# A change to a kernel

A Trainium2 kernel in raw Bass. Each change is traced through the code before it is run; then its result is given, and at the end why.

## The inputs

From the reference program:

~~~python
D_MODEL = 1024
BATCH = 1
SEQ = 1024
DEPTH = 1
HEAD_DIM = 64
ATTN_GROUPS = ((128, 1), (512, 4), (2048, 16))
HEADS_PER_GROUP = 4
N_ATTN_HEADS = HEADS_PER_GROUP * len(ATTN_GROUPS)
ATTN_WIDTH = N_ATTN_HEADS * HEAD_DIM
ATTN_OUT_WIDTH = HEADS_PER_GROUP * HEAD_DIM
LRU_WIDTH = D_MODEL
LRU_BLOCKS = 16
LRU_BLOCK_WIDTH = LRU_WIDTH // LRU_BLOCKS
LRU_C = 8.0
CONV_WIDTH = 4
N_EXPERTS = 16
CAPACITY_FACTOR = 2
EXPERT_FF = 2 * D_MODEL
ROPE_THETA = 10000.0
NORM_EPS = 1e-6
NEG_INF = -1e30
IN_WIDTH = 3 * ATTN_WIDTH + 2 * LRU_WIDTH + 2 * D_MODEL
IN_SPLITS = (ATTN_WIDTH, 2 * ATTN_WIDTH, 3 * ATTN_WIDTH, 3 * ATTN_WIDTH + LRU_WIDTH,
             3 * ATTN_WIDTH + 2 * LRU_WIDTH, 3 * ATTN_WIDTH + 2 * LRU_WIDTH + D_MODEL)
kernel_name = 'hybrid_dilated_attn_rglru_ec_moe_block'
~~~

The reference program's inputs, by name, type and shape:

~~~text
x: float32 [1, 1024, 1024]
c: float32 [1, 1024]
positions: int32 [1, 1024]
w_ada: float32 [1, 1024, 6144]
b_ada: float32 [1, 6144]
norm1_w: float32 [1, 1024]
w_in: float32 [1, 1024, 6400]
q_norm_w: float32 [1, 12, 64]
k_norm_w: float32 [1, 12, 64]
conv_w: float32 [1, 4, 1, 1024]
conv_b: float32 [1, 1024]
lru_w_a: float32 [1, 2, 16, 64, 64]
lru_b_a: float32 [1, 2, 1024]
lru_w_x: float32 [1, 2, 16, 64, 64]
lru_b_x: float32 [1, 2, 1024]
lru_lambda: float32 [1, 2, 1024]
w_attn_branch: float32 [1, 256, 1024]
w_lru_branch: float32 [1, 1024, 1024]
w_out: float32 [1, 1024, 1024]
norm2_w: float32 [1, 1024]
w_router: float32 [1, 1024, 16]
w_gate: float32 [1, 16, 1024, 2048]
w_up: float32 [1, 16, 1024, 2048]
w_down: float32 [1, 16, 2048, 1024]
~~~

## The kernel

This version passes the check below. Parts that the changes do not touch are left out, as marked.

~~~python
from contextlib import ExitStack
import numpy as np
import concourse.bass as bass
from concourse import mybir
P = 128
F32 = mybir.dt.float32
F32R = mybir.dt.float32r
I32 = mybir.dt.int32
U32 = mybir.dt.uint32
ALU = mybir.AluOpType
ACT = mybir.ActivationFunctionType
AX = mybir.AxisListType
D = 1024
T = 1024
KC = D // P
TT = T // P
HALF = 512
HD = 64
GROUPS = 3
ROWS = 32
# ... lines 21 to 29 left out
RAW = 3
# ... lines 31 to 41 left out
C_EPS = C_ONE + 1
# ... lines 43 to 54 left out
C_GROUP = C_ROW0 + TT
C_SLOT = C_GROUP + E
# ... lines 57 to 108 left out
class Build:
# ... lines 110 to 114 left out
        self.items = {}
        counts = {"ada": 0, "split": 0, "pe": 0}
        self.freed_by = []
        for kind, n, reader in self.plan:
# ... lines 119 to 134 left out
        self.split_ready = self.sem("split_ready")
        self.pair_done = self.sem("pair_done")
# ... lines 137 to 141 left out
        self.hi = self.sb("hi_ring", [P, 2, D], F32R, ctx)
        self.lo = self.sb("lo_ring", [P, 2, D], F32R, ctx)
# ... lines 144 to 147 left out
    def sem(self, name):
        return self.ctx.enter_context(self.nc.semaphore(name))
# ... lines 150 to 162 left out
        if kind in ("v", "ga", "gl"):
# ... lines 164 to 172 left out
        if kind in ("lru", "vv"):
# ... lines 174 to 177 left out
    def fetch_count(self, sp, total):
        while self.issued < total:
            u = self.issued
            k, m, _ = self.plan[u]
            if u >= RAW:
                group, count = self.freed_by[u - RAW]
# ... lines 184 to 208 left out
        if kind in ("lru", "vv"):
# ... lines 210 to 213 left out
    def shaped(self, ring, kind, slot):
        if kind == "v":
            return ring[:, slot, :].rearrange("p (c n) -> p c n", c=4)
        if kind in ("lru", "vv"):
            return ring[:, slot, :].rearrange("p (c n) -> p c n", c=2)
        if kind == "out":
            return ring[:, slot, :]
        return ring[:, slot, :].rearrange("p (c n) -> p c n", c=KC)
    def split_high(self, act, kind, n, i):
        k = self.items[(kind, n)] + i
        if (kind, n) == ("vv", 2):
            n = 0
        self.arrived(act, kind, n)
        if k >= 2:
            act.wait_ge(self.pair_done, k - 1)
        self.nc.scalar.activation(self.shaped(self.hi, kind, k % 2), self.item(kind, n, i),
                                  ACT.Copy).then_inc(self.hi_ready, 1)
    def split_low(self, dve, kind, n, i):
        k = self.items[(kind, n)] + i
        if (kind, n) == ("vv", 2):
            n = 0
        dve.wait_ge(self.hi_ready, k + 1)
        self.nc.vector.tensor_tensor(self.shaped(self.lo, kind, k % 2), self.item(kind, n, i),
                                     self.shaped(self.hi, kind, k % 2).bitcast(F32),
                                     ALU.subtract).then_inc(self.split_ready, 1)
    def project(self, out2, kind, n, i, moving_hi, moving_lo, halves=(0, 1)):
        k = self.items[(kind, n)] + i
        self.nc.tensor.wait_ge(self.split_ready, k + 1)
        whi, wlo = (self.shaped(r, kind, k % 2) for r in (self.hi, self.lo))
        for half in halves:
            cols = slice(half * HALF, (half + 1) * HALF)
            for c in range(KC):
                for w, a in ((whi, moving_hi), (whi, moving_lo), (wlo, moving_hi)):
                    last = self.nc.tensor.matmul(out2[:, cols], w[:, c, :], a[:, c, cols],
                                                 start=(c == 0 and w is whi and a is moving_hi),
                                                 stop=(c == KC - 1 and w is wlo))
        if 1 in halves:
            last.then_inc(self.pair_done, 1)
        return last
FIRST_COLS, LATER_COLS = slice(0, P), slice(P, T)
class Chain:
    def __init__(self, eng, sem, n=0):
        self.eng, self.sem, self.n = eng, sem, n
# ... lines 257 to 260 left out
def out_high(b, act, g, n):
    b.arrived(act, "out", n)
    b.nc.scalar.activation(g.h_hi[:, 2 * n:2 * n + 2, :], b.unit("out", n), ACT.Copy).then_inc(b.out_hi, 1)
def out_low(b, dve, g, n, parts=(0, 1)):
    dve.wait_ge(b.out_hi, n + 1)
    if len(parts) == 2:
        b.nc.vector.tensor_tensor(g.h_lo[:, 2 * n:2 * n + 2, :], b.unit("out", n),
                                  g.h_hi[:, 2 * n:2 * n + 2, :].bitcast(F32), ALU.subtract).then_inc(b.out_read, 1)
# ... lines 269 to 292 left out
        at = 2 * ada_columns(u) + i
        last = b.nc.tensor.matmul(ps_mod[:, at:at + 1], acc[:, u % 2, i * P:(i + 1) * P],
                                  ones_col, start=True, stop=True)
    last.then_inc(acc_free, 1)
def stage_front(b, g):
# ... lines 298 to 303 left out
    with ExitStack() as ctx:
# ... lines 305 to 309 left out
        v_ps, v_read, link, mod_ready = b.sem("v_ps"), b.sem("v_read"), b.sem("dve_link"), b.sem("mod_ready")
# ... lines 311 to 317 left out
        h_hi, h_lo, pool_link = b.sem("h_hi"), b.sem("h_lo"), b.sem("pool_link")
# ... lines 319 to 372 left out
        def _(act):
# ... lines 374 to 388 left out
            for t in range(TT):
# ... lines 390 to 394 left out
                nc.scalar.activation(std[:, t:t + 1], ss[:, t:t + 1], ACT.Sqrt, scale=1.0 / D,
                                     bias=const[:, C_EPS:C_EPS + 1]).then_inc(x_std, 1)
            for i in range(2):
                b.split_high(act, "qk", 0, i)
            for t in range(TT // 2, TT):
# ... lines 400 to 402 left out
                for dst, c in ((xt_six[:, 4:6, tile], 0), (xt_two[:, :, tile], 2)):
                    nc.scalar.activation(dst, bank[:, c:c + 2, :], ACT.Copy).then_inc(xt_read_act, 1)
            act.wait_ge(xt_read, dve_reads(TT - 1))
            act.wait_ge(xt_read_act, act_reads(TT - 1))
            for c in range(KC):
                if c == KC - 2:
                    act.wait_ge(folded, 256)
                    act.wait_ge(h_lo, 2)
                    nc.scalar.activation(sin[:, :], angle[:, :], ACT.Sin, scale=const[:, C_SIGN:C_SIGN + 1]).then_inc(trig, 1)
                    nc.scalar.activation(cos[:, :], angle[:, :], ACT.Abs).then_inc(trig, 1)
                    act.wait_ge(trig, 2)
                    nc.scalar.activation(cos[:, :], cos[:, :], ACT.Sin, scale=-1.0,
                                         bias=const[:, C_PI2:C_PI2 + 1]).then_inc(trig, 1)
                act.wait_ge(mod1_ready, c // 2 + 1)
                nc.scalar.activation(g.h_hi[:, c, :], x_t(c), ACT.Identity, scale=mod[:, 8 + c:9 + c],
                                     bias=mod[:, c:c + 1]).then_inc(h_hi, 1)
            b.split_high(act, "qk", 1, 0)
            for j in range(n_qk):
                act.wait_ge(b.pair_done, item(j) + 1)
# ... lines 422 to 427 left out
                nc.scalar.activation(raw_qk[:, j % 2, :], proj_out(j), ACT.Identity,
                                     scale=par_a[:, w:w + 1]).then_inc(sq_ready, 1)
                if j == 0:
                    for at in (0, ROWS):
                        nc.scalar.activation(head_rows[at:at + ROWS, :, :],
                                             const[at:at + ROWS, C_ID + at:C_ID + at + n_heads].unsqueeze(2).to_broadcast(
                                                 [ROWS, n_heads, HD]), ACT.Copy).then_inc(rstd_hi, 1)
                    nc.scalar.activation(head_rows[2 * ROWS:P, :, :],
                                         const[2 * ROWS:P, C_ID:C_ID + n_heads].unsqueeze(2).to_broadcast(
                                             [P - 2 * ROWS, n_heads, HD]), ACT.Copy).then_inc(rstd_hi, 1)
                    nc.scalar.activation(r_split[2 * ROWS:P, :],
                                         const[2 * ROWS:P, C_ID:C_ID + 1].to_broadcast([P - 2 * ROWS, T]),
                                         ACT.Copy).then_inc(rstd_hi, 1)
# ... lines 441 to 450 left out
            def v0_out(t):
                act.wait_ge(v_ps, t + 1)
                nc.scalar.activation(g.v0[:, t, :], ps_a[:, t % 4, 0:UNIT], ACT.Copy).then_inc(v_read, 1)
# ... lines 454 to 458 left out
            for h in range(2):
                nc.scalar.activation(rstd[:, halves[h]], ps_s[ROWS * h:ROWS * (h + 1), h, :], ACT.Sqrt,
                                     bias=const[0:ROWS, C_EPS:C_EPS + 1]).then_inc(std_ready, 1)
            for t in range(3, V0_TILES):
# ... lines 463 to 465 left out
                if t == lag - 4:
                    act.wait_ge(inverted, 1)
                    nc.scalar.activation(r_split[0:ROWS, :], rstd[:, :], ACT.Copy).then_inc(rstd_hi, 1)
            b.split_high(act, "vv", 0, 1)
            for i in range(2):
                b.split_high(act, "vv", 1, i)
            for t in range(4):
                act.wait_ge(v_ps, V0_TILES + t + 1)
# ... lines 474 to 479 stand in the diff
        @block.gpsimd
        def _(pool):
# ... lines 482 to 503 left out
        def _(dve):
# ... lines 505 to 538 left out
            def modulate(c):
                dve.wait_ge(h_hi, c + 1)
                chain(nc.vector.tensor_scalar(x_t(c), x_t(c), mod[:, 8 + c:9 + c], mod[:, c:c + 1], ALU.mult, ALU.add))
                nc.vector.tensor_tensor(g.h_lo[:, c, :], x_t(c), g.h_hi[:, c, :].bitcast(F32), ALU.subtract).then_inc(h_lo, 1)
# ... lines 543 to 589 left out
            for m in range(V0_TILES - lag):
                normalise(m)
                b.split_low(dve, "vv", 0, m)
            for k, (r, m, t) in enumerate(vv_steps):
                if V0_TILES - lag + k < n_spread:
                    normalise(V0_TILES - lag + k)
                if (r, m, t) in ((0, 0, 3), (0, 1, 3)):
                    b.split_low(dve, "vv", 1, m)
                if (r, m, t) in ((1, 2, 3), (1, 3, 3)):
# ... lines 599 to 604 stand in the diff
            nc.vector.scalar_tensor_tensor(out=mod[:, 32:40], in0=mod[:, 32:40], scalar=1.0,
                                           in1=par_a[:, A_N2:A_N2 + 8], op0=ALU.add,
                                           op1=ALU.mult).then_inc(mod_ready, 1)
        @block.tensor
        def _(pe):
# ... lines 610 to 656 left out
            def first_two(c):
                pe.wait_ge(h_lo, c + 1)
                for i in range(2):
                    k = item(i)
                    pe.wait_ge(b.split_ready, k + 1)
                    whi, wlo = (b.shaped(r, "qk", k % 2) for r in (b.hi, b.lo))
# ... lines 663 to 666 left out
                    if c == KC - 1:
                        last.then_inc(b.pair_done, 1)
# ... lines 669 to 707 left out
            for part in range(2):
                pe.wait_ge(b.split_ready, k + part + 1)
# ... lines 710 to 713 left out
            for t in range(V0_TILES):
# ... lines 715 to 718 left out
                if t == V0_TILES - 2:
# ... lines 720 to 722 left out
                    first_part.then_inc(b.pair_done, 1)
# ... lines 724 to 726 left out
                if t == V0_TILES - 1:
                    v0_part(t, 1)
                    pe.wait_ge(v_ps, V0_TILES)
                    pe.sem_inc(b.pair_done, 1)
# ... lines 731 to 735 left out
            for k, (r, m, t) in enumerate(vv_steps):
                if t == 0:
                    pe.wait_ge(b.split_ready, vv_item(m) + 1)
                first, final = m == (0, 2)[r], m == vv_last[r]
# ... lines 740 to 751 left out
                if final:
                    last.then_inc(v_ps, 1)
                    if t == 3 and r == 1:
                        pe.wait_ge(v_ps, V0_TILES + 4 * r + 4)
                        pe.sem_inc(b.pair_done, 1)
                elif t == 3 and (r, m) not in ((0, 2), (0, 3)):
                    last.then_inc(b.pair_done, 1)
# ... lines 759 to 761 left out
                    ada_sum(b, pe, {1: 21, 3: 22, 5: 23}[m], acc, g.acc_free, ps_mod, const[:, C_ONE:C_ONE + 1])
def stage_attention(b, g):
# ... lines 764 to 770 stand in the diff
        t_ps, t_read_act, t_read_dve = b.sem("t_ps"), b.sem("t_read_act"), b.sem("t_read_dve")
# ... lines 772 to 777 stand in the diff
        prob_t = [own_t[:, 0, :], own_t[:, 1, :], spare_t[:, 0, :], spare_t[:, 1, :]]
        own0 = b.sb("own0", [P, 2, 2, 2, TT], ctx=ctx)
# ... lines 780 to 783 left out
        ps_s, ps_e = g.ps_proj[:, 0:3, :], g.ps_proj[:, 3, :]
        ps_x, ps_y = (g.ps_proj[:, n:n + 2, :].rearrange("p a n -> p (a n)") for n in (0, 2))
# ... lines 786 to 791 stand in the diff
        row12, row0 = const[:, C_ROW12:C_ROW0], const[:, C_ROW0:C_GROUP]
        spread_bank = lambda h, n: (ps_t, ps_o)[n // 2][:, n % 2, :] if h else ps_e
        block = ctx.enter_context(nc.Block())
        def window(m):
            first, end = max(0, P * m - HD), min(T, P * m + P + HD)
            at = first - (P * m - HD)
# ... lines 798 to 802 left out
        def _(pe):
            def scores(k):
                h, m = steps[k]
                tile, keys1 = slice(m * P, (m + 1) * P), slice(m // 2 * WINDOW, (m // 2 + 1) * WINDOW)
                at, end, first, last_key = window(m)
# ... lines 808 to 813 left out
                score(0, 2, ps_s[:, 2, 0:P], tile).then_inc(s_ps, 1)
# ... lines 815 to 817 left out
                score(0, 1, ps_s[:, 0, WINDOW:HALF], keys1).then_inc(s_ps, 1)
                pe.wait_ge(s_ps, 3 * k + 1)
                score(1, 2, ps_s[:, 2, P:2 * P], tile).then_inc(s_ps, 1)
            def transpose(u):
# ... lines 822 to 826 left out
                for n, (at, _, _) in enumerate(blocks0(m)):
                    nc.tensor.transpose(ps_t[:, 0, n * P:(n + 1) * P], prob[:, u % SCORED, at:at + P], ident)
                for n in range(2, 5):
                    last = nc.tensor.transpose(flat_t[:, n * P:(n + 1) * P], prob[:, u % SCORED, n * P:(n + 1) * P], ident)
                last.then_inc(t_ps, 1)
            def values(k):
                h, m = steps[k]
# ... lines 834 to 854 stand in the diff
                nc.tensor.matmul(ps_e[:, WINDOW:WINDOW + P], to12, wide[:, 0, 0:P], start=True, stop=True).then_inc(made, 1)
            def join_spread(h, n):
                pe.wait_ge(fed, 3 * h + 3)
                if h:
# ... lines 859 to 864 stand in the diff
                for i in range(4):
                    for s in range(2):
                        at = s * TT + 4 * (n % 2) + i
                        last = nc.tensor.matmul(spread_bank(h, n)[HD * s:HD * (s + 1), i * P:(i + 1) * P],
                                                by[:, at:at + 1].to_broadcast([P, HD]), ident, start=True, stop=True)
                last.then_inc(made, 1)
            parts = [lambda: join_out(0), lambda: None, lambda: join_back(0)] + [lambda n=n: join_spread(0, n) for n in range(4)]
# ... lines 872 to 877 stand in the diff
                        values(k - 2)
                    transpose(2 * k - 1)
                if 0 <= k - JOIN_AT - 1 < len(parts):
# ... lines 881 to 894 stand in the diff
                h, m = steps[u // 2]
                at, end, _, _ = window(m)
                p = prob[:, u % SCORED, :]
                act.wait_ge(max0, u + 1)
                nc.scalar.activation(p[:, at:end], p[:, at:end], ACT.Exp, scale=-1.0, bias=own0[:, h, 0, u % 2, m:m + 1],
                                     accum_out=own0[:, h, 1, u % 2, m:m + 1])
                act.wait_ge(max12, u + 1)
                nc.scalar.activation(p[:, WINDOW:KEYS], p[:, WINDOW:KEYS], ACT.Exp, scale=-1.0,
                                     bias=own12[:, h, 0, u % 2, m:m + 1],
                                     accum_out=own12[:, h, 1, u % 2, m:m + 1]).then_inc(p_ready, 1)
            def evacuate(u):
                act.wait_ge(t_ps, u + 1)
# ... lines 907 to 912 stand in the diff
            for u in range(n_units):
                softmax(u)
# ... lines 915 to 926 stand in the diff
            def maximum(u):
                h, m = steps[u // 2]
                at, end, _, _ = window(m)
                p, s = prob[:, u % SCORED, :], u % 2
                dve.wait_ge(s_ps, 3 * (u // 2) + 3)
                if u >= SCORED:
                    dve.wait_ge(t_ps, u - SCORED + 1)
# ... lines 934 to 944 left out
                dve.sem_inc(s_read, 1)
# ... lines 946 to 949 left out
                nc.vector.tensor_copy(prob_t[u % 4][:, HALF:KEYS], flat_t[:, HALF:KEYS]).then_inc(t_read_dve, 1)
            def keep(k):
# ... lines 952 to 958 stand in the diff
            two = lambda ap: ap.rearrange("p (q r) -> p q r", q=2)
            def join_out(h):
# ... lines 961 to 964 left out
                dve.sem_inc(fed, 1)
            def join_gap(h):
# ... lines 967 to 977 left out
                dve.sem_inc(gap_ready, 1)
            def join_back(h):
# ... lines 980 to 992 left out
                dve.sem_inc(fed, 1)
            def join_scale(h):
# ... lines 995 to 1002 left out
                dve.sem_inc(fed, 1)
            def join_mix(h, n):
                dve.wait_ge(made, 6 * h + 3 + n)
                dve.wait_ge(o_read, TT * (h + 1))
# ... lines 1007 to 1010 left out
                part = out12(h)[:, cols]
                nc.vector.tensor_tensor(part, part, spread_bank(h, n), ALU.mult).then_inc(mixed, 1)
# ... lines 1013 to 1016 left out
            for k in range(len(steps) + 1):
# ... lines 1018 to 1022 left out
                    maximum(2 * k + 1)
                if k:
                    evacuate(2 * k - 1)
# ... lines 1026 to 1032 stand in the diff
                    parts[k - JOIN_AT - 1]()
            keep(len(steps) - 1)
            join_out(1)
# ... lines 1036 to 1043 stand in the diff
    dve.wait_ge(b.pair_done, b.items[("xy", j)] + 1)
    y = g.area[:, (8 + j % 2) * T:(9 + j % 2) * T]
    w = lambda tap: g.par_b[:, B_CW + KC * tap + j:B_CW + KC * tap + j + 1]
    link(b.nc.vector.tensor_scalar(y, x, w(2), g.par_b[:, B_CB + j:B_CB + j + 1], ALU.mult, ALU.add))
    for tap, dst, src in ((0, y[:, 2:T], x[:, 0:T - 2]), (1, y[:, 1:T], x[:, 0:T - 1]), (3, y[:, 0:T - 1], x[:, 1:T])):
        ins = b.nc.vector.scalar_tensor_tensor(out=dst, in0=src, scalar=w(tap), in1=dst, op0=ALU.mult, op1=ALU.add)
        if tap < 3:
            link(ins)
    ins.then_inc(g.conv_done, 1)
def stage_lru(b, g):
# ... lines 1054 to 1060 stand in the diff
        link_act = b.sem("lru_link_act")
        wg = lambda j: g.acc[:, j % 2, :].rearrange("p (w n) -> p w n", n=P)
        recur, inp, decay, root, xc = (g.area[:, 2 * n * T:2 * (n + 1) * T].rearrange("p (a n) -> p a n", a=2)
                                       for n in range(5))
        crossed = b.sb("crossed", [P, 2, T], ctx=ctx)
        block_rows = [slice(0, HD), slice(HD, P)]
        DECAY, INPUT = 0, 1
        small = b.sb("small", [P, 4, 16], ctx=ctx)
        c4, c2n, half_bias = b.sb("c4", [P, 16], ctx=ctx), b.sb("c2n", [P, 16], ctx=ctx), b.sb("hb", [P, 32], ctx=ctx)
        ps_x, ps_y = g.ps_proj[:, 0:2, :], g.ps_proj[:, 2:4, :]
        ps_ga, ps_gx = b.ps("ps_gate_a", [P, 2, HALF], ctx), b.ps("ps_gate_x", [P, 2, HALF], ctx)
        flat = lambda t: t[:, :, :].rearrange("p a n -> p (a n)")
# ... lines 1073 to 1075 left out
        F, B = 0, 1
# ... lines 1077 to 1098 left out
                    gate_weights(j + 1)
        @block.scalar
        def _(act):
# ... lines 1102 to 1108 stand in the diff
                nc.scalar.activation(recur[:, way, :], flat(ps_ga), ACT.Tanh, scale=0.5,
                                     bias=half_bias[:, k:k + 1]).then_inc(sem[tanh], 1)
                if j:
                    act.wait_ge(sem[last_read], j)
                nc.scalar.activation(inp[:, way, :], flat(ps_gx), ACT.Tanh, scale=0.5,
                                     bias=half_bias[:, 16 + k:17 + k]).then_inc(sem[tanh], 1)
# ... lines 1115 to 1127 stand in the diff
                    b.split_high(act, "xy", j + 2, i)
                elif j + 2 == KC:
                    b.split_high(act, "ga", 0, i)
                elif i == 0:
                    b.split_high(act, "gl", 0, 0)
            for j in range(KC):
# ... lines 1134 to 1137 left out
                if j + 1 == KC:
                    act.wait_ge(sem["lru_done"], KC - 1)
                    act.wait_ge(b.pair_done, b.items[("ga", 0)] + 1)
                    nc.scalar.activation(g.gate(0), flat(ps_x), ACT.Tanh, scale=0.5).then_inc(g.gate_tanh, 1)
                for way in (F, B):
                    nc.scalar.activation(root[:, way, :], root[:, way, :], ACT.Sqrt).then_inc(sem["sqrt"], 1)
# ... lines 1144 to 1146 left out
            act.wait_ge(b.pair_done, b.items[("ga", 0)] + 2)
            nc.scalar.activation(g.third_gate, flat(ps_y), ACT.Tanh, scale=0.5).then_inc(g.gate_tanh, 1)
        @block.vector
        def _(dve):
            link = g.dve_chain = Chain(dve, g.dve_chain.sem, g.dve_chain.n)
            def conv_of(j):
                if j >= 2:
                    dve.wait_ge(sem["lru_done"], j - 1)
                conv(b, g, dve, link, j, flat(ps_x))
            def before_root(j, way, tanh):
# ... lines 1157 to 1171 stand in the diff
            link(nc.vector.reciprocal(s, s))
            link(nc.vector.tensor_tensor(s, e, s, ALU.mult))
            link(nc.vector.tensor_tensor(s2, s, s, ALU.mult))
            link(nc.vector.tensor_scalar(q, s2, 1.0 / 17, None, ALU.mult))
            for n in (15, 13, 11, 9, 7, 5, 3):
                link(nc.vector.scalar_tensor_tensor(out=q, in0=q, scalar=1.0 / n, in1=s2, op0=ALU.add, op1=ALU.mult))
            link(nc.vector.scalar_tensor_tensor(out=q, in0=q, scalar=1.0, in1=s, op0=ALU.add, op1=ALU.mult))
            link(nc.vector.tensor_scalar(q, q, 2.0, None, ALU.mult))
            link(nc.vector.tensor_scalar(s, par[:, B_LAM:B_LAM + 16], -1.0, 0.0, ALU.mult, ALU.max))
            link(nc.vector.tensor_tensor(q, q, s, ALU.add))
            link(nc.vector.tensor_scalar(c4[:, :], q, -4.0, None, ALU.mult))
# ... lines 1183 to 1189 stand in the diff
                elif j + 2 == KC:
                    b.split_low(dve, "ga", 0, i)
                elif i == 0:
                    b.split_low(dve, "gl", 0, 0)
            for j in range(KC):
                if j + 1 < KC:
                    conv_of(j + 1)
                next_item(j, 0)
# ... lines 1198 to 1209 stand in the diff
                    b.split_low(dve, "gl", 0, 1)
                dve.wait_ge(sem["scan_f"], j + 1)
                link(nc.vector.tensor_tensor(h, h, inp[:, B, :], ALU.add))
                dve.wait_ge(sem["gelu_done"], j + 1)
                nc.vector.tensor_tensor(g.lru_t[:, j, :], g.lru_t[:, j, :], h, ALU.mult).then_inc(sem["lru_done"], 1)
        @block.tensor
        def _(pe):
# ... lines 1217 to 1225 left out
            def second_gate(chunks):
                k = b.items[("ga", 0)] + 1
                pe.wait_ge(b.split_ready, k + 1)
                whi, wlo = (b.shaped(ring, "ga", k % 2) for ring in (b.hi, b.lo))
                for c in chunks:
                    for h in range(2):
                        cols = slice(h * HALF, (h + 1) * HALF)
                        for m, (w, a) in enumerate(((whi, g.h_hi), (whi, g.h_lo), (wlo, g.h_hi))):
                            last = nc.tensor.matmul(ps_y[:, h, :], w[:, c, :], a[:, c, cols],
                                                    start=(c == 0 and m == 0), stop=(c == KC - 1 and m == 2))
                    if c == KC - 1:
                        last.then_inc(b.pair_done, 1)
# ... lines 1238 to 1251 stand in the diff
                pe.wait_ge(sem["tanh_f"], 2 * j + 2)
                gates(j, B, "gates_b")
            second_gate(range(2, KC))
            pe.wait_ge(g.gate_tanh, 1)
            b.project(flat(ps_x), "gl", 0, 0, g.h_hi, g.h_lo)
            pe.wait_ge(g.gate_tanh, 2)
            b.project(flat(ps_y), "gl", 0, 1, g.h_hi, g.h_lo, halves=(0,))
def merge_parts(b, g, ctx):
# ... lines 1260 to 1275 left out
    flat = lambda t: t[:, :, :].rearrange("p a n -> p (a n)")
# ... lines 1277 to 1286 left out
    def piece_free(eng, k):
        if k >= 2 and k % 2 == 0:
            eng.wait_ge(piece_done, k // 2)
        elif k >= 2:
            eng.wait_ge(b.pair_done, lru_item(k - 2) + 1)
    def leave(eng, step, banks, copy):
        o, h = steps[step]
        for n in banks:
            if n < 3:
                eng.wait_ge(step_ps, 3 * step + n + 1)
            else:
                eng.wait_ge(b.pair_done, lru_item(KC * step + KC - 1) + 1)
            copy(g.merged[:, 4 * o + n, h * HALF:(h + 1) * HALF], ps_b[:, n, :])
    def merge_sync(sp):
        b.fetch_count(sp, len(b.plan))
    def merge_scalar(act):
        copy = lambda dst, src: nc.scalar.activation(dst, src, ACT.Copy).then_inc(left_act, 1)
        def tanh(p):
            act.wait_ge(b.pair_done, item(p) + 1)
            if p >= 4:
                act.wait_ge(merged_done, 2 * (p // 4) - 1 + p % 2)
            for cols in (FIRST_COLS, LATER_COLS) if p == n_gates - 1 else (slice(0, T),):
                nc.scalar.activation(gate(p)[:, cols], gate_out(p)[:, cols], ACT.Tanh, scale=0.5).then_inc(gate_tanh, 1)
        for k in range(n_pieces):
# ... lines 1311 to 1315 left out
            nc.scalar.activation(piece_hi[:, k % 2, :], piece(k), ACT.Copy).then_inc(piece_hi_ready, 1)
            if k and k % KC == 0:
                leave(act, k // KC - 1, (0, 1), copy)
        def attn_high(n, h):
            if n == h == 0:
                act.wait_ge(b.pair_done, lru_item(n_pieces - 1) + 1)
            else:
                act.wait_ge(branch_ps, 2 * n + h)
            if h == 0:
                act.wait_ge(attn_in, 16 * (n + 1))
                nc.scalar.activation(wa_hi[:, :, :], w_attn[:, :, :], ACT.Copy).then_inc(attn_hi_ready, 1)
            nc.scalar.activation(piece_hi[:, :, :], attn_half(h), ACT.Copy).then_inc(attn_hi_ready, 1)
# ... lines 1328 to 1350 left out
    def merge_vector(dve):
# ... lines 1352 to 1367 left out
        def gated(c, cols=slice(0, T), part=0):
            p = 4 * (c // 2) + 2 + c % 2
            dve.wait_ge(gate_tanh, p + 1 + part)
# ... lines 1371 to 1379 left out
        def add(c, cols=slice(0, T), part=0):
            p = 4 * (c // 2) + c % 2
            dve.wait_ge(lru_gated, c + 1 + part)
# ... lines 1383 to 1434 left out
    def merge_tensor(pe):
        b.project(gate_out(3), *gate_of(3), g.h_hi, g.h_lo, halves=(1,))
        for k in range(n_pieces):
            step, c = divmod(k, KC)
            if k % 2 == 0:
                pe.wait_ge(b.split_ready, lru_item(k) + 1)
            pe.wait_ge(piece_lo_ready, k + 1)
            whi, wlo = (b.shaped(r, "lru", lru_item(k) % 2)[:, c % 2, :] for r in (b.hi, b.lo))
# ... lines 1443 to 1451 left out
            last.then_inc(piece_done if k % 2 == 0 else b.pair_done, 1)
# ... lines 1453 to 1480 left out
        pe.wait_ge(b.split_ready, k + 1)
        whi, wlo = (b.shaped(r, "gl", k % 2) for r in (b.hi, b.lo))
# ... lines 1483 to 1490 left out
        last.then_inc(b.pair_done, 1)
# ... lines 1492 to 1497 left out
def out_parts(b, g, ctx, out, h2_dram):
# ... lines 1499 to 1504 left out
    sem = {n: b.sem("out_" + n) for n in names}
# ... lines 1506 to 1513 left out
    part, group_sum = b.sb("router_part", [P, P], ctx=ctx), g.const[:, C_GROUP:C_SLOT]
# ... lines 1515 to 1569 left out
    def out_scalar(act):
        def row(r):
            act.wait_ge(sem["rows_ps"], ROW_ORDER.index(r) + 1)
            for h, bank in enumerate(row_banks(r)):
                nc.scalar.activation(rows(r)[:, h * HALF:(h + 1) * HALF], bank, ACT.Copy,
                                     scale=0.5 if r == 0 else 1.0).then_inc(sem["rows_ready"], 1)
# ... lines 1576 to 1606 left out
        for t in range(TT):
# ... lines 1608 to 1614 left out
            nc.scalar.activation(stat[:, t % 2, 1:2], stat[:, t % 2, 3:4], ACT.Sqrt, scale=1.0 / D,
                                 bias=stat[:, t % 2, 4:5]).then_inc(sem["std"], 1)
# ... lines 1617 to 1655 left out
        chain = g.dve_chain = Chain(dve, g.dve_chain.sem, g.dve_chain.n)
# ... lines 1657 to 1725 left out
        chain(nc.vector.scalar_tensor_tensor(out=picked_out, in0=ranks, scalar=slot, in1=token, op0=ALU.is_equal,
                                             op1=ALU.mult, accum_out=token_f[:, :]))
# ... lines 1728 to 1843 left out
TURNS = {2: 0, 4: 1, 7: 2, 8: "x", 9: 3}
# ... lines 1845 to 1857 left out
    kind, q = TILES[t]
# ... lines 1859 to 1865 left out
def stage_experts(b, g, out, h2_dram, before):
    nc, d = b.nc, b.dram
    with ExitStack() as ctx:
# ... lines 1869 to 1876 left out
        h_hi, h_lo = b.sb("moe_h_hi", [P, 4, 4, P], F32R, ctx), b.sb("moe_h_lo", [P, 4, 4, P], F32R, ctx)
# ... lines 1878 to 1900 left out
        at = {name: t for t, name in enumerate(TILES)}
# ... lines 1902 to 1933 left out
        def _(act):
# ... lines 1935 to 1940 left out
            def turn(count, what):
                src, hi, _ = turn_view(what)
# ... lines 1943 to 1957 left out
            def expert(e, first=False, last=False):
                turns = FIRST_TURNS if first else TURNS
                for t, (kind, q) in enumerate(TILES):
                    if first and t == CHOICE_AFTER:
                        sorted_lists()
                    if t in turns and not (last and turns[t] == "x"):
                        count = turns_before(e, turns[t], first) + 1
# ... lines 1965 to 1975 left out
        def _(dve):
# ... lines 1977 to 1983 left out
            def turn(count, what):
                src, hi, lo = turn_view(what)
# ... lines 1986 to 2000 left out
            def expert(e, last=False):
                for t, (kind, q) in enumerate(TILES):
                    if kind == "up":
                        hide(e, t, q)
                    if t in TURNS and not (last and TURNS[t] == "x"):
                        count = turns_before(e, TURNS[t]) + 1
# ... lines 2007 to 2119 left out
        def _(pe):
# ... lines 2121 to 2145 left out
            def split_ready(e, t, halves, first):
# ... lines 2147 to 2220 left out
        g.area = flat_tiles[:, ring_end:]
        g.h_hi, g.h_lo = b.sb("h_hi", [P, KC, T], F32R), b.sb("h_lo", [P, KC, T], F32R)
# ... lines 2223 to 2247 left out
            g.lru_t = b.sb("lru_t", [P, KC, T], ctx=mixer)
# ... lines 2249 to 2269 left out
~~~

## The check

Each version is built for the chip and then run in the instruction-level simulator with its race detector on. The run must end, and the outputs must be finite and agree with the reference within bounds. A version can fail by a data race, a semaphore race, a deadlock, NaN or inf, wrong values, a read of memory that it has not written, or a refusal by the build. The simulator fills memory that was never written with NaN and refuses most reads of bytes that still belong to an earlier tile.

## Change 1, to the kernel above

~~~diff
--- before.py
+++ after.py
@@ -474,6 +474,7 @@
                 nc.scalar.activation(g.v12[:, t, :], ps_a[:, t, :], ACT.Copy).then_inc(v_read, 1)
             for i in range(2):
                 b.split_high(act, "vv", 2, i)
+            b.split_high(act, "xy", 0, 0)
             for t in range(4):
                 act.wait_ge(v_ps, V0_TILES + 4 + t + 1)
                 nc.scalar.activation(g.v12[:, 4 + t, :], ps_a[:, t, :], ACT.Copy).then_inc(v_read, 1)
@@ -599,6 +600,7 @@
                     b.split_low(dve, "vv", 2, m - 2)
                 if (r, m, t) in ((0, 0, 1), (0, 2, 1), (1, 4, 1)):
                     ada_unit(b, dve, chain, {0: 21, 2: 22, 4: 23}[m], acc, g.acc_free, cact)
+            b.split_low(dve, "xy", 0, 0)
             dve.wait_ge(g.acc_free, 24)
             chain(nc.vector.tensor_tensor(mod[:, 16:48], ps_mod[:, 16:48], par_a[:, A_BADA + 16:A_BADA + 48],
                                           ALU.add))
@@ -764,7 +766,11 @@
     nc = b.nc
     steps = [(h, m) for h in range(2) for m in range(TT)]
     n_units = 2 * len(steps)
-    SCORED, JOIN_AT, SPLIT_AT = 3, TT, (5, 11)
+    SCORED, JOIN_AT = 3, TT
+    SPLIT_AT = {5: (0, 1), 19: (1, 0)}
+    FILL = [10, 8, 5, 5, 5, 5, 5, 5, 6, 6, 6, 6, 0, 8, 8, 8]
+    HALF_FILL = 3 * KC
+    LEAVE_AT = {14: 0, 15: 1, 23: 2}
     with ExitStack() as ctx:
         s_ps, s_read = b.sem("s_ps"), b.sem("s_read")
         max0, max12, p_ready = b.sem("max0_ready"), b.sem("max12_ready"), b.sem("p_ready")
@@ -772,6 +778,7 @@
         pv_done, o_read = b.sem("pv_done"), b.sem("o_read")
         fed, made, gap_ready, gap_exp = b.sem("join_fed"), b.sem("join_made"), b.sem("join_gap"), b.sem("join_exp")
         mixed = b.sem("join_mixed")
+        fill_done, fill_out = b.sem("fill_done"), b.sem("fill_out")
         prob = b.sb("prob", [P, SCORED, KEYS], ctx=ctx)
         own_t = b.sb("prob_t", [P, 2, KEYS], ctx=ctx)
         spare_t = b.raw[:, b.order[("xy", 2)] % RAW, 0:2 * KEYS].rearrange("p (s n) -> p s n", s=2)
@@ -786,6 +793,9 @@
         ps_t = b.ps("ps_t", [P, 2, HALF], ctx)
         ps_o = b.ps("ps_o", [P, 2, HALF], ctx)
         const = g.const
+        values_out = ps_o[:, 0, 0:2 * P]
+        fill_bank = lambda part: ps_e if part == 1 else ps_o[:, 1, :]
+        fill_place = lambda part: g.area[:, (6, 4)[part // 2] * T + part % 2 * HALF:(6, 4)[part // 2] * T + (part % 2 + 1) * HALF]
         flat_t = ps_t[:, :, :].rearrange("p a n -> p (a n)")
         ident = const[:, C_ID:C_ID + P]
         to0, to12 = const[:, C_TO0:C_TO12], const[:, C_TO12:C_ROW12]
@@ -834,21 +844,41 @@
                 heads = [slice((2 * h + s) * HD, (2 * h + s + 1) * HD) for s in range(2)]
                 pe.wait_ge(t_read_act, 2 * k + 2)
                 pe.wait_ge(t_read_dve, 2 * k + 2)
-                if k >= 2:
-                    pe.wait_ge(o_read, k - 1)
+                if k:
+                    pe.wait_ge(o_read, k)
                 tiles = [(g.v0[:, m + n, :], rows) for n, (_, *rows) in enumerate(blocks0(m))]
                 tiles += [(v, (0, P)) for v in (g.v12[:, 2 * (m // 2), :], g.v12[:, 2 * (m // 2) + 1, :], g.v12[:, m, UNIT:])]
                 for n, (v, (first, end)) in enumerate(tiles):
                     for s in range(2):
                         at = 0 if n < 2 else P
-                        last = nc.tensor.matmul(ps_o[HD * s:HD * (s + 1), k % 2, at:at + P], v[first:end, heads[s]],
+                        last = nc.tensor.matmul(values_out[HD * s:HD * (s + 1), at:at + P], v[first:end, heads[s]],
                                                 prob_t[(2 * k + s) % 4][first:end, n * P:(n + 1) * P],
                                                 start=n in (0, 2), stop=n in (1, 4))
                 last.then_inc(pv_done, 1)
+            def fill(first, count):
+                for i in range(first, first + count):
+                    part, at = divmod(i, HALF_FILL)
+                    k = b.items[("xy", 0)] + part // 2
+                    if at == 0:
+                        pe.wait_ge(b.split_ready, k + 1)
+                        if part >= 2:
+                            pe.wait_ge(fill_out, (1, 3)[part - 2])
+                    c, m = divmod(at, 3)
+                    whi, wlo = (b.shaped(r, "xy", k % 2) for r in (b.hi, b.lo))
+                    w, a = ((whi, g.h_hi), (whi, g.h_lo), (wlo, g.h_hi))[m]
+                    last = nc.tensor.matmul(fill_bank(part), w[:, c, :], a[:, c, part % 2 * HALF:(part % 2 + 1) * HALF],
+                                            start=(at == 0), stop=(at == HALF_FILL - 1))
+                    if at == HALF_FILL - 1:
+                        last.then_inc(fill_done, 1)
+                        if part % 2:
+                            pe.wait_ge(fill_done, part + 1)
+                            pe.sem_inc(b.pair_done, 1)
             def join_out(h):
                 pe.wait_ge(fed, 3 * h + 1)
                 if h:
                     pe.wait_ge(mixed, 4)
+                else:
+                    pe.wait_ge(fill_out, 2)
                 nc.tensor.matmul(ps_e[:, 0:WINDOW], to0, wide[:, 0, :], start=True, stop=True).then_inc(made, 1)
             def join_back(h):
                 pe.wait_ge(fed, 3 * h + 2)
@@ -859,6 +889,7 @@
                     pe.wait_ge(t_read_act, n_units)
                     pe.wait_ge(t_read_dve, n_units)
                     pe.wait_ge(o_read, len(steps))
+                    pe.wait_ge(fill_out, 4)
                 elif n:
                     pe.wait_ge(mixed, n)
                 by = small[:, 5 + n // 2, :]
@@ -872,6 +903,7 @@
             for k in range(len(steps) + 1):
                 if k < len(steps):
                     scores(k)
+                    fill(sum(FILL[:k]), FILL[k])
                 if k:
                     transpose(2 * k - 2)
                     if k >= 2:
@@ -881,14 +913,13 @@
                     parts[k - JOIN_AT - 1]()
             values(len(steps) - 1)
             pe.wait_ge(s_read, n_units)
-            b.project(ps_x, "xy", 0, 0, g.h_hi, g.h_lo, (0,))
+            b.project(ps_x, "xy", 1, 0, g.h_hi, g.h_lo, (0,))
             join_out(1)
-            b.project(ps_x, "xy", 0, 0, g.h_hi, g.h_lo, (1,))
+            b.project(ps_x, "xy", 1, 0, g.h_hi, g.h_lo, (1,))
             join_back(1)
-            b.project(ps_y, "xy", 0, 1, g.h_hi, g.h_lo, (0,))
+            b.project(ps_y, "xy", 1, 1, g.h_hi, g.h_lo, (0,))
             for n in range(4):
                 join_spread(1, n)
-            b.project(ps_y, "xy", 0, 1, g.h_hi, g.h_lo, (1,))
         @block.scalar
         def _(act):
             def softmax(u):
@@ -907,6 +938,11 @@
                 if u >= 4:
                     act.wait_ge(pv_done, u // 2 - 1)
                 nc.scalar.activation(prob_t[u % 4][:, 0:HALF], ps_t[:, 0, :], ACT.Copy).then_inc(t_read_act, 1)
+            def leave(part):
+                act.wait_ge(fill_done, part + 1)
+                if part == 0:
+                    act.wait_ge(s_ps, 3 * TT)
+                nc.scalar.activation(fill_place(part), fill_bank(part), ACT.Copy).then_inc(fill_out, 1)
             def join_gap(h):
                 act.wait_ge(gap_ready, h + 1)
                 nc.scalar.activation(small[:, 2, :], small[:, 2, :], ACT.Exp).then_inc(gap_exp, 1)
@@ -915,12 +951,15 @@
                 if u:
                     evacuate(u - 1)
                 if u in SPLIT_AT:
-                    b.split_high(act, "xy", 0, SPLIT_AT.index(u))
+                    b.split_high(act, "xy", *SPLIT_AT[u])
+                if u in LEAVE_AT:
+                    leave(LEAVE_AT[u])
                 if u == 2 * (JOIN_AT + 2):
                     join_gap(0)
             evacuate(n_units - 1)
+            leave(3)
+            b.split_high(act, "xy", 1, 1)
             join_gap(1)
-            b.split_high(act, "xy", 1, 0)
         @block.vector
         def _(dve):
             chain = g.dve_chain = Chain(dve, g.dve_chain.sem, g.dve_chain.n)
@@ -952,7 +991,7 @@
                 h, m = steps[k]
                 dve.wait_ge(pv_done, k + 1)
                 both = g.area[:, 0:4 * T].rearrange("p (n t) -> p n t", t=T)[:, h::2, :]
-                nc.vector.tensor_copy(both[:, :, m * P:(m + 1) * P], ps_o[:, k % 2, 0:2 * P].rearrange("p (n q) -> p n q", n=2)
+                nc.vector.tensor_copy(both[:, :, m * P:(m + 1) * P], values_out.rearrange("p (n q) -> p n q", n=2)
                                       ).then_inc(o_read, 1)
             by_tile = lambda ap: ap.rearrange("p (t r) -> p t r", t=TT)
             there, top, gaps, dens, total, scale, scale12 = (small[:, n, :] for n in range(7))
@@ -1026,7 +1065,7 @@
                     if k >= 2:
                         keep(k - 2)
                 if 2 * k - 1 in SPLIT_AT:
-                    b.split_low(dve, "xy", 0, SPLIT_AT.index(2 * k - 1))
+                    b.split_low(dve, "xy", *SPLIT_AT[2 * k - 1])
                 if k == JOIN_AT:
                     join_out(0)
                 if 0 <= k - JOIN_AT - 1 < len(parts):
@@ -1036,8 +1075,9 @@
             join_gap(1)
             join_back(1)
             join_scale(1)
-            conv(b, g, dve, chain, 0, ps_x)
-            b.split_low(dve, "xy", 1, 0)
+            b.split_low(dve, "xy", 1, 1)
+            dve.wait_ge(fill_out, 2)
+            conv(b, g, dve, chain, 0, g.area[:, 6 * T:7 * T])
             for n in range(4):
                 join_mix(1, n)
 def conv(b, g, dve, link, j, x):
@@ -1054,7 +1094,7 @@
     nc, d = b.nc, b.dram
     with ExitStack() as ctx:
         names = ["gate_in0", "gate_in1", "crossed0", "crossed1", "gates_f", "gates_b",
-                 "tanh_f", "tanh_b", "half_tanh", "ix", "sqrt", "w_f", "w_b", "u_f", "u_b",
+                 "tanh_f", "tanh_b", "ix", "sqrt", "weighted", "driven",
                  "scan_f", "lru_done", "gelu_done", "lam_exp", "decay"]
         sem = {n: b.sem("lru_" + n) for n in names}
         sem["conv_done"] = g.conv_done
@@ -1102,7 +1142,7 @@
             link = Chain(act, link_act)
             def gelu(j):
                 act.wait_ge(b.pair_done, item(j, 1) + 1)
-                nc.scalar.activation(g.lru_t[:, j, :], flat(ps_y), ACT.Gelu_apprx_tanh).then_inc(sem["gelu_done"], 1)
+                nc.scalar.activation(g.lru_t[:, j, :], flat(ps_y) if j else g.area[:, 4 * T:5 * T], ACT.Gelu_apprx_tanh).then_inc(sem["gelu_done"], 1)
             def direction(j, way, gates, tanh, last_read):
                 k = KC * way + j
                 act.wait_ge(sem[gates], j + 1)
@@ -1115,13 +1155,11 @@
                 act.wait_ge(sem[tanh], 2 * j + 1)
                 link(nc.scalar.activation(decay[:, way, :], recur[:, way, :], ACT.Exp, scale=c4[:, k:k + 1],
                                           bias=c4[:, k:k + 1]))
-                nc.scalar.activation(root[:, way, :], recur[:, way, :], ACT.Tanh, scale=c2n[:, k:k + 1],
-                                     bias=c2n[:, k:k + 1]).then_inc(sem["half_tanh"], 1)
-                act.wait_ge(sem["half_tanh"], 2 * j + way + 1)
+                link(nc.scalar.activation(root[:, way, :], recur[:, way, :], ACT.Tanh, scale=c2n[:, k:k + 1],
+                                          bias=c2n[:, k:k + 1]))
             link(nc.scalar.activation(small[:, 0, :], par[:, B_LAM:B_LAM + 16], ACT.Abs))
             nc.scalar.activation(small[:, 0, :], small[:, 0, :], ACT.Exp, scale=-1.0).then_inc(sem["lam_exp"], 1)
             gelu(0)
-            b.split_high(act, "xy", 1, 1)
             act.wait_ge(sem["decay"], 1)
             def next_item(j, i):
                 if j + 2 < KC:
@@ -1157,15 +1195,15 @@
                 dve.wait_ge(sem[tanh], 2 * j + 2)
                 nc.vector.scalar_tensor_tensor(out=inp[:, way, :], in0=inp[:, way, :], scalar=1.0,
                                                in1=xc[:, j % 2, :], op0=ALU.add, op1=ALU.mult).then_inc(sem["ix"], 1)
-            def after_root(j, way, w, u):
+            def after_root(j, way):
                 dve.wait_ge(sem["sqrt"], 2 * j + way + 1)
                 nc.vector.scalar_tensor_tensor(out=root[:, way, :], in0=decay[:, way, :], scalar=1.0,
-                                               in1=root[:, way, :], op0=ALU.add, op1=ALU.mult).then_inc(sem[w], 1)
-                dve.wait_ge(sem[w], j + 1)
+                                               in1=root[:, way, :], op0=ALU.add, op1=ALU.mult).then_inc(sem["weighted"], 1)
+                dve.wait_ge(sem["weighted"], 2 * j + way + 1)
                 dve.wait_ge(sem["ix"], 2 * j + way + 1)
                 nc.vector.scalar_tensor_tensor(out=inp[:, way, :], in0=inp[:, way, :], scalar=0.5,
-                                               in1=root[:, way, :], op0=ALU.mult, op1=ALU.mult).then_inc(sem[u], 1)
-                dve.wait_ge(sem[u], j + 1)
+                                               in1=root[:, way, :], op0=ALU.mult, op1=ALU.mult).then_inc(sem["driven"], 1)
+                dve.wait_ge(sem["driven"], 2 * j + way + 1)
             e, s, s2, q = (small[:, n, :] for n in range(4))
             dve.wait_ge(sem["lam_exp"], 1)
             link(nc.vector.tensor_scalar(s, e, 2.0, None, ALU.add))
@@ -1183,7 +1221,6 @@
             link(nc.vector.tensor_scalar(c2n[:, :], q, 2.0, None, ALU.mult))
             nc.vector.tensor_scalar(half_bias[:, :], par[:, B_BA:B_BA + 32], 0.5, None,
                                     ALU.mult).then_inc(sem["decay"], 1)
-            b.split_low(dve, "xy", 1, 1)
             def next_item(j, i):
                 if j + 2 < KC:
                     b.split_low(dve, "xy", j + 2, i)
@@ -1198,12 +1235,12 @@
                 before_root(j, F, "tanh_f")
                 next_item(j, 1)
                 before_root(j, B, "tanh_b")
-                after_root(j, F, "w_f", "u_f")
+                after_root(j, F)
                 h = xc[:, j % 2, :]
                 dve.wait_ge(sem["ix"], 2 * j + 2)
                 nc.vector.tensor_tensor_scan(h, decay[:, F, :], inp[:, F, :], 0.0, ALU.mult,
                                              ALU.add).then_inc(sem["scan_f"], 1)
-                after_root(j, B, "w_b", "u_b")
+                after_root(j, B)
                 back = inp[:, B, ::-1]
                 link(nc.vector.tensor_tensor_scan(back, decay[:, B, ::-1], back, 0.0, ALU.mult, ALU.add))
                 if j + 1 == KC:
@@ -1238,14 +1275,18 @@
             for j in range(KC):
                 kind, n = ("xy", j + 1) if j + 1 < KC else ("ga", 0)
                 pe.wait_ge(sem["conv_done"], j + 1)
-                b.project(flat(ps_x), kind, n, 0, g.h_hi, g.h_lo)
+                if j:
+                    b.project(flat(ps_x), kind, n, 0, g.h_hi, g.h_lo)
                 pe.wait_ge(sem[f"gate_in{j % 2}"], 64 * (j // 2 + 1))
                 pe.wait_ge(sem[f"crossed{j % 2}"], 32 * (j // 2 + 1))
                 if j:
                     pe.wait_ge(sem["tanh_b"], 2 * j)
                 gates(j, F, "gates_f")
-                pe.wait_ge(sem["gelu_done"], j + 1)
-                if j + 1 < KC:
+                if j:
+                    pe.wait_ge(sem["gelu_done"], j + 1)
+                if j == 0:
+                    b.project(flat(ps_y), kind, n, 1, g.h_hi, g.h_lo, (1,))
+                elif j + 1 < KC:
                     b.project(flat(ps_y), kind, n, 1, g.h_hi, g.h_lo)
                 else:
                     second_gate(range(0, 2))
~~~

### Trace

1. Hunks in order.
- Front ACT and DVE: add `split_high` and `split_low` of ("xy",0,0); hi/lo ring, `hi_ready`, `split_ready`, `pair_done`.
- `SPLIT_AT` becomes {5:(0,1), 19:(1,0)}; new `FILL`, `HALF_FILL`=24, `LEAVE_AT`.
- New semaphores `fill_done`, `fill_out`.
- `values_out` is ps_o bank 0. `fill_bank`: part 1 is ps_e, the others ps_o bank 1. `fill_place`: area 6T..7T (parts 0,1), 4T..5T (parts 2,3).
- `values`: waits `o_read>=k`, writes bank 0; new `fill`.
- `join_out(0)` waits `fill_out>=2`; `join_spread(1,n)` waits `fill_out>=4`.
- `fill` called after `scores(k)`; tail projects become ("xy",1,*), the last half moves out.
- ACT `leave`, new split order; `keep` reads `values_out`.
- DVE tail: `split_low("xy",1,1)`, `conv` reads area 6T..7T.
- LRU: semaphores merged into `weighted` and `driven`, `half_tanh` replaced by `link`; `gelu(0)` reads area 4T..5T; two splits removed; PE loop special-cases j=0.

2. Fill schedule. Prefix sums of `FILL` before step k: 0,10,18,23,28,33,38,43,48,54,60,66,72,72,80,88, total 96 = 4×24. Part 0 (i 0..23) ends at k=3. Part 1 (24..47) starts at k=3, ends at k=7. Part 2 (48..71) runs k=8..11. Part 3 (72..95) runs k=13..15. With K = `items[("xy",0)]`, parts 0,1 use item K and parts 2,3 item K+1.

3. `pair_done` sequence. `if part % 2` gives K+1 at k=7 and K+2 at k=15; project ("xy",1,0) half 1 gives K+3; the LRU project `(1,)` gives K+4. The item order is unchanged. The front `split_high("xy",0,0)` waits `pair_done>=K-1`, the same value form as for any item; the last front increment waits `v_ps`, and ACT still copies v12 tiles 4..7 only after the split. Does the PE need those copies to reach K-1? K-1 covers items up to K-2, ("vv",2,0), incremented on the `elif t == 3` line before the final step. The `v_read` waits in lines 740 to 751 are left out. The fetch waits (lines 184 to 208) are left out as well.

4. Deadlock through `fill_out`? Part 2 start (k=8, after `scores(8)`) waits `fill_out>=1`: `leave(0)` at u=14, after `softmax(14)` (needs `s_ps>=24` through DVE, scores(7)) and `evacuate(13)` (`t_ps>=14`, transpose(13) at k=7; `pv_done>=5`, values(4) at k=6). All precede fill at k=8. Part 3 start (k=13) waits `fill_out>=3`: `leave(2)` at u=23 needs scores(11), transpose(22) at k=12, `fill_done>=3` at k=11; met, and `FILL[12]`=0 leaves room. On the way ACT passes `split_high("xy",1,0)` at u=19, waiting `pair_done>=K+1` (k=7, met), and `join_gap(0)` at u=20, fed by PE `join_out(0)` at k=9, which waits `fill_out>=2` (u=15, transpose(14) at k=8). No cycle.

5. Tail. `leave(3)` needs `fill_done>=4` (k=15). `split_high("xy",1,1)` needs `pair_done>=K+2` (k=15). ACT `join_gap(1)` follows; the PE then needs `split_ready>=K+4` for the ps_y project, which DVE gives after `join_scale(1)`, itself behind PE `join_back(1)`, issued earlier. It resolves.

6. `split_ready` at part 2: `>=K+2`. ACT u=5 waits `pair_done>=K`, given in the front; DVE splits at k=3. Slot (K+2)%2 is overwritten at u=19 only after `pair_done>=K+1`, which follows `pe.wait_ge(fill_done, part + 1)`. Reads of the slot are complete by then.

7. PSUM groups. Bank 1 of ps_o now holds only fill groups until `join_spread(1,3)`, guarded by `fill_out>=4`. Bank 0 is rewritten by `values(k)` after `o_read>=k`, the completion of `keep(k-1)`; `values(k)` sits at PE step k+2 and `keep(k-1)` at DVE step k+1, ahead of anything that needs it. The Trainium skill, "PSUM — Partial Sum Buffer", states that a first matmul clears written-bits for its own bank and quadrants only, so `start` in bank 0 or ps_s banks 0..2 leaves the open fill groups intact. ps_e holds part 1 over k=3..7, `leave(1)` reads it after `fill_done>=2`, and `join_out(0)` overwrites after `fill_out>=2`. The tail ps_y half 0 is bank 2, half 1 is bank 3 (ps_e); the latter is written in the LRU stage after `conv_done>=1`, as DVE's `join_scale(1)` precedes `conv`.

8. Semaphore races on the new counters. `fill_done` increments come from PE matmuls only; the Trainium skill, "TensorE: Matmul & The Clock Gate", states matmuls complete in program order. `fill_out` comes from ACT alone. `pair_done` `sem_inc` follows a wait on `fill_done`, and the next engine increment comes later in PE order. `weighted` and `driven` take one increment per call and an immediate wait at 2j+way+1: j=0 gives 1,2; j=7 gives 15,16. Consistent. `link` on the root Tanh replaces inc-and-wait; `Chain`'s call body is left out.

9. New reads. `conv(0)` reads area 6T..7T after `fill_out>=2`, both halves written by `leave(0)`, `leave(1)`; it still waits `pair_done>=K+1` and writes y at 8T..9T, disjoint. `gelu(0)` reads 4T..5T, written by `leave(2)`, `leave(3)` on the same engine. Is that read ordered after completion? It waits `pair_done>=item(0,1)+1`=K+2, which does not cover `leave(3)`. A stage boundary lies between, and two `link`-style steps precede it; the block-end handling is not printed.

10. New writes to area. Who else holds 4T..7T during attention? `keep` writes 0..4T only. `leave(0)` waits `s_ps>=24`, all scores of h=0 complete, which suggests 6T..7T held h=0 queries or keys; `leave(1)` follows on the same queue after that wait. `leave(2)` at u=23 writes 4T..4.5T while scores(12..15) of h=1 are still to run. The placement of q, k, `wide`, `small` and `out12` is left out, so this overlap cannot be shown.

11. LRU aliasing. `recur` is 0..2T, `inp` 2T..4T, `decay` 4T..6T, `root` 6T..8T, `xc` 8T..10T. `decay[:, F, :]` is 4T..5T, the bytes `gelu(0)` reads. The Exp in `direction(0, F, ...)` overwrites them on ACT after `act.wait_ge(sem[tanh], 1)`, the completion of a later ACT instruction than `gelu(0)`. The Trainium skill, "PSUM — Partial Sum Buffer", gives the ScalarE queue as strict FIFO; that page does not spell out completion order, so this closure rests on that wait. `root[:, F, :]` is 6T..7T, read by `conv(0)`; ACT waits `gates_f>=1`, and the PE waits `conv_done>=1` before `gates`. Closed.

12. Removed waits at j=0. `gelu_done>=1` guarded ps_y against `gelu(0)`, which no longer reads ps_y. The skipped ps_x project was done in the attention tail after `s_read>=n_units`; `conv_of(1)` waits `pair_done>=K+3`. `gelu(1)` waits K+4, given by the half `(1,)` project. At j=1 the ps_y project waits `gelu_done>=2`; the transitive order then covers `gelu(0)`. Does `decay` at j=0 still follow `gelu(0)` without it? Only by step 11.

13. Weighing. No printed line yields a certain fault: counts in steps 2 to 6 agree, banks in step 7 are exclusive. The riskiest new accesses are `leave(2)` into 4T..5T, whose other tenants are unprinted, and the `decay[:, F, :]` overwrite after `gelu(0)`, closed by `act.wait_ge(sem[tanh], 2 * j + 1)`. If either fails, a data race is the form. The forecast is a pass.

Verdict before the run: it passes the check (chance of passing: 66 in 100).

### Result

The version passed the check.

## Why change 1 passed

A near version failed with a data race:

~~~text
PsumBankConflict: PSUM bank conflict (core 0): PE WRITE(ps_o) and the earlier DVE READ(ps_o) both use PSUM bank 6, partitions 0-31, and nothing orders them: the earlier instruction is DVE instruction #320 and engine PE is only synchronized with DVE instructions through #319.
Prior Instruction I-3672 : DVE TensorCopy wait:S[pv_done]>=1 out=[dt.float32@tiles_set+6144:[[16384, 128], [2048, 2], [1, 128]]] in=[dt.float32@ps_o_set:[[1024, 128], [1, 256]]]  update:S[o_read]++1
[cut]
~~~

From that version to this one:

~~~diff
--- before.py
+++ after.py
@@ -794,5 +794,5 @@
         ps_o = b.ps("ps_o", [P, 2, HALF], ctx)
         const = g.const
-        out_of = lambda k: ps_o[:, 0, k % 2 * 2 * P:(k % 2 + 1) * 2 * P]
+        values_out = ps_o[:, 0, 0:2 * P]
         fill_bank = lambda part: ps_e if part == 1 else ps_o[:, 1, :]
         fill_place = lambda part: g.area[:, (6, 4)[part // 2] * T + part % 2 * HALF:(6, 4)[part // 2] * T + (part % 2 + 1) * HALF]
@@ -845,6 +845,6 @@
                 pe.wait_ge(t_read_act, 2 * k + 2)
                 pe.wait_ge(t_read_dve, 2 * k + 2)
-                if k >= 2:
-                    pe.wait_ge(o_read, k - 1)
+                if k:
+                    pe.wait_ge(o_read, k)
                 tiles = [(g.v0[:, m + n, :], rows) for n, (_, *rows) in enumerate(blocks0(m))]
                 tiles += [(v, (0, P)) for v in (g.v12[:, 2 * (m // 2), :], g.v12[:, 2 * (m // 2) + 1, :], g.v12[:, m, UNIT:])]
@@ -852,5 +852,5 @@
                     for s in range(2):
                         at = 0 if n < 2 else P
-                        last = nc.tensor.matmul(out_of(k)[HD * s:HD * (s + 1), at:at + P], v[first:end, heads[s]],
+                        last = nc.tensor.matmul(values_out[HD * s:HD * (s + 1), at:at + P], v[first:end, heads[s]],
                                                 prob_t[(2 * k + s) % 4][first:end, n * P:(n + 1) * P],
                                                 start=n in (0, 2), stop=n in (1, 4))
@@ -992,5 +992,5 @@
                 dve.wait_ge(pv_done, k + 1)
                 both = g.area[:, 0:4 * T].rearrange("p (n t) -> p n t", t=T)[:, h::2, :]
-                nc.vector.tensor_copy(both[:, :, m * P:(m + 1) * P], out_of(k).rearrange("p (n q) -> p n q", n=2)
+                nc.vector.tensor_copy(both[:, :, m * P:(m + 1) * P], values_out.rearrange("p (n q) -> p n q", n=2)
                                       ).then_inc(o_read, 1)
             by_tile = lambda ap: ap.rearrange("p (t r) -> p t r", t=TT)
~~~

The exposed place is `ps_o`. The fill takes `ps_o[:, 1, :]`, so `values` loses its second bank and all of its output lands in `ps_o[:, 0, ...]`.

The near version kept the double buffer as columns of that one bank: `out_of(k)` gives columns 0 to 255 for even k and 256 to 511 for odd k, under `if k >= 2: pe.wait_ge(o_read, k - 1)`. `values(1)` then waits on no `o_read` while `keep(0)` may still read the other half. The message names that read (DVE TensorCopy, `pv_done>=1`, 256 columns of `ps_o`, increments `o_read`); the PE write is likely `values(1)`.

The rule comes from the Trainium skill, "PSUM — Partial Sum Buffer", and the message agrees with it: two engines on one bank and quadrant collide even at disjoint columns, so the guard goes by bank. On a chip that means a collision error and wrong reads (not run).

The lagged wait also stood in the earlier passing kernel, protected there by `ps_o[..., k % 2, ...]`, which put neighbouring steps in different banks.

This version holds through `if k: pe.wait_ge(o_read, k)`: `values(k)` starts after `keep(k-1)` has completed, and `keep(k)` waits `pv_done >= k + 1`, so PE and DVE alternate on the bank. The simulator pass settles nothing further about the chip.

The trace in hindsight. Step 7 decided it: `values(k)` waits `o_read>=k`, the completion of `keep(k-1)`; it did not rank this as the riskiest access. Step 9 is false in "two `link`-style steps precede it": one `link(...)` (the Abs) precedes `gelu(0)`, followed by an Exp that increments `lam_exp`. Step 10 is false in "scores(12..15)": `leave(2)` comes after `evacuate(22)`, which waits for `transpose(22)`, and the PE issues that after `scores(12)` at k=12, so only scores(13..15) can still be to run. The prefix sums and part ranges of step 2 recount correctly. Steps 3, 8, 9 and 10 rested on left-out lines, and step 10 guessed the earlier tenant of 6T..7T. The pass settles, for the simulator only, the doubts on `leave(2)` into 4T..4.5T, `gelu(0)` after `leave(3)`, and the `decay[:, F, :]` overwrite.

To carry over. When a PSUM double buffer that alternated banks is folded into one bank, check that the PE write waits for the completion of the immediately preceding DVE read; disjoint columns of one bank and quadrant do not allow the old lagged wait.
